# A change to a kernel

A Trainium2 kernel in Tile. Each change is traced through the code before it is run; then its result is given, and at the end why.

## The inputs

From the reference program:

~~~python
D_MODEL = 1024
BATCH = 1
SEQ = 256
DEPTH = 2
RMS_EPS = 1e-6
SSD_WIDTH = D_MODEL
SSD_HEAD_DIM = 64
SSD_HEADS = SSD_WIDTH // SSD_HEAD_DIM
SSD_GROUPS = 2
SSD_HEADS_PER_GROUP = SSD_HEADS // SSD_GROUPS
SSD_STATE = 64
SSD_CONV = 4
SSD_CHUNK = 128
SSD_CONV_DIM = SSD_WIDTH + 2 * SSD_GROUPS * SSD_STATE
GLA_HEADS = 8
GLA_VALUE_WIDTH = D_MODEL
GLA_KEY_WIDTH = D_MODEL // 2
GLA_HEAD_K = GLA_KEY_WIDTH // GLA_HEADS
GLA_HEAD_V = GLA_VALUE_WIDTH // GLA_HEADS
GLA_GATE_RANK = 16
GLA_GATE_NORMALIZER = 16.0
GLA_CHUNK = 64
EVEN_SPLITS = (SSD_WIDTH, SSD_CONV_DIM, SSD_HEADS, GLA_KEY_WIDTH, GLA_KEY_WIDTH, GLA_VALUE_WIDTH, GLA_GATE_RANK, GLA_VALUE_WIDTH)
EVEN_IN_WIDTH = sum(EVEN_SPLITS)
EVEN_MIX_WIDTH = SSD_WIDTH + GLA_VALUE_WIDTH
MOBA_HEADS = 16
MOBA_HEAD_DIM = 64
MOBA_WIDTH = MOBA_HEADS * MOBA_HEAD_DIM
MOBA_BLOCK = 256
MOBA_TOPK = 3
MOBA_Q_CHUNK = 32
ODD_IN_WIDTH = 4 * MOBA_WIDTH
N_EVEN = (DEPTH + 1) // 2
N_ODD = DEPTH // 2
def setup_inputs(seed: int = 0) -> dict:
    key = jax.random.key(seed)
    ks = jax.random.split(key, 20)
    nrm = jax.random.normal
    f32 = jnp.float32
    dt_init = jnp.exp(jax.random.uniform(ks[6], (N_EVEN, SSD_HEADS), f32, np.log(1e-3), np.log(1e-1)))
    return {
        'x': nrm(ks[0], (BATCH, SEQ, D_MODEL), f32),
        'even_norm': 1.0 + 0.02 * nrm(ks[1], (N_EVEN, D_MODEL), f32),
        'even_w_in': nrm(ks[2], (N_EVEN, D_MODEL, EVEN_IN_WIDTH), f32) * D_MODEL ** -0.5,
        'even_conv_w': nrm(ks[3], (N_EVEN, SSD_CONV, SSD_CONV_DIM), f32) * SSD_CONV ** -0.5,
        'even_conv_b': 0.02 * nrm(ks[4], (N_EVEN, SSD_CONV_DIM), f32),
        'even_a_log': jnp.log(jax.random.uniform(ks[5], (N_EVEN, SSD_HEADS), f32, 1.0, 16.0)),
        'even_dt_bias': dt_init + jnp.log(-jnp.expm1(-dt_init)),
        'even_d_skip': 1.0 + 0.1 * nrm(ks[7], (N_EVEN, SSD_HEADS), f32),
        'even_ssd_norm': 1.0 + 0.02 * nrm(ks[8], (N_EVEN, SSD_WIDTH), f32),
        'even_gate_w2': nrm(ks[9], (N_EVEN, GLA_GATE_RANK, GLA_KEY_WIDTH), f32) * GLA_GATE_RANK ** -0.5,
        'even_gate_b': 0.1 * nrm(ks[10], (N_EVEN, GLA_KEY_WIDTH), f32),
        'even_gla_norm': 1.0 + 0.02 * nrm(ks[11], (N_EVEN, GLA_HEAD_V), f32),
        'even_w_out': nrm(ks[12], (N_EVEN, EVEN_MIX_WIDTH, D_MODEL), f32) * EVEN_MIX_WIDTH ** -0.5,
        'odd_norm': 1.0 + 0.02 * nrm(ks[13], (N_ODD, D_MODEL), f32),
        'odd_w_in': nrm(ks[14], (N_ODD, D_MODEL, ODD_IN_WIDTH), f32) * D_MODEL ** -0.5,
        'odd_w_out': nrm(ks[15], (N_ODD, MOBA_WIDTH, D_MODEL), f32) * MOBA_WIDTH ** -0.5,
        'final_norm': 1.0 + 0.02 * nrm(ks[16], (D_MODEL,), f32),
    }
def setup_inputs(seed=0):
    import zlib
    import numpy as np
    out = dict(_drawn_inputs(seed))
    spreads = {}
    factors = {'even_conv_b': 4.038,
     'even_ssd_norm': 5.808,
     'even_gate_b': 3.917,
     'even_gla_norm': 7.981,
     'odd_norm': 8.0,
     'final_norm': 2.857}
    for name, (base, spread) in spreads.items():
        noise = np.random.default_rng([zlib.crc32(name.encode()), seed]).standard_normal(out[name].shape)
        drawn = base * np.exp(spread * noise) if base else spread * noise
        out[name] = jnp.asarray(drawn.astype(out[name].dtype))
    for name, factor in factors.items():
        out[name] = (out[name] * factor).astype(out[name].dtype)
    return out
~~~

## The kernel

This version passes the check below. Parts that the changes do not touch are left out, as marked.

~~~python
import heapq
import numpy as np
import concourse.bass as bass
import concourse.tile as tile
from concourse import mybir
from concourse._compat import with_exitstack
F32 = mybir.dt.float32
F32R = mybir.dt.float32r
AF = mybir.ActivationFunctionType
ALU = mybir.AluOpType
AX = mybir.AxisListType
P = 128
T = 256
D = 1024
KB = D // P
EPS = 1e-6
NEG = -1e30
NW = 7
NWARM = 20
CUTS_A0 = tuple((k, 1) for k in range(8))
AHEAD = 4
DL = {"ss": 1350, "rb": 5000, "gt": 1500, "ac": 7300, "act": 2600, "lg": 2150, "ln": 2250, "cb": 12400,
      "pair0": 11900, "pair1": 9700, "gla0": 650, "glagap": 3650, "gla1": 3350, "gla2": 8700, "r2": 10000,
      "turn": 4150, "rb1": 4000, "at0": 2600, "at2": 4350, "at3": 1800, "gqk": 250}
ORDER_A = (8, 9, "a1", 0, 10, 1, 11, 2, 14, 3, 13, 5, 12, 4, 15, 16, 6, "a3", 7, 17, "a2", "a4")
GLA_NEEDS = ("a3", "a3", "a4", "a4")
C_EN, C_SN, C_ON = 0, 8, 16
C_CW, C_CB, C_GB, C_DS, C_GN = 24, 64, 74, 78, 86
C_DTB, C_AL = 87, 103
C_N = 119
M_ID, M_TRI, M_MASK, M_SEL = 0, 128, 384, 768
M_N = 784
@with_exitstack
def trunk(ctx, tc, xT_d, x_d, cst_d, mat_d, gw2_d, fn_d, wa_d, wb_d, wc_d, wv_d, wp_d, wf_d, out_d):
    nc = tc.nc
    V, S, G, TE = nc.vector, nc.scalar, nc.gpsimd, nc.tensor
    cpool = ctx.enter_context(tc.tile_pool(name="consts", bufs=1))
    wraw = ctx.enter_context(tc.tile_pool(name="wraw", bufs=4))
    whi = ctx.enter_context(tc.tile_pool(name="whi", bufs=NW))
    wlo = ctx.enter_context(tc.tile_pool(name="wlo", bufs=NW))
    big = ctx.enter_context(tc.tile_pool(name="big", bufs=1))
    tmp = ctx.enter_context(tc.tile_pool(name="tmp", bufs=2))
    sm = ctx.enter_context(tc.tile_pool(name="sm", bufs=2))
    psg = ctx.enter_context(tc.tile_pool(name="psg", bufs=4, space=bass.MemoryType.PSUM))
    psm = ctx.enter_context(tc.tile_pool(name="psm", bufs=4, space=bass.MemoryType.PSUM))
    ctx.enter_context(tc.manual_schedule(engines={mybir.EngineType.PE}))
    def pg(name):
        return psg.tile([P, 512], F32, name=name, tag="g")
    def pm(name):
        return psm.tile([P, 512], F32, name=name, tag="m")
    def fetch(src, kbs, cols, name):
        raw = wraw.tile([P, kbs, cols], F32, name="r_" + name, tag="raw")
        nc.sync.dma_start(raw, src)
        return raw
    def split(raw, kbs, cols, name):
        hi = whi.tile([P, kbs, cols], F32R, name="h_" + name, tag="hi")
        lo = wlo.tile([P, kbs, cols], F32R, name="l_" + name, tag="lo")
        S.activation(hi, raw, AF.Copy)
        V.tensor_sub(lo, raw, hi.bitcast(F32))
        return hi, lo
    pieces, index, got, raws = [], {}, [], []
    def plan(key, src, kbs, cols):
        index[key] = len(pieces)
        pieces.append((key, src, kbs, cols))
    def prefetch(end):
        for j in range(len(got), min(len(pieces), end)):
            k_, src, kbs, cols = pieces[j]
            name = "_".join(str(q_) for q_ in k_)
            if j >= len(raws):
                raws.append(fetch(src, kbs, cols, name))
            got.append(split(raws[j], kbs, cols, name))
    def need(key, oldest=None):
        i = index[key]
        prefetch(max(i + 1, min(i + AHEAD, index[oldest or key] + NW)))
        return got[i]
    def plan_tm(name, src):
        for q_ in range(4):
            plan((name, q_), src[:, 2 * q_:2 * q_ + 2, :], 2, src.shape[2])
    for k0, n_ in CUTS_A0:
        plan(("a0", k0), wa_d[0][:, k0:k0 + n_, :], n_, 416)
    for j in ORDER_A:
        if isinstance(j, str):
            plan_tm(j, wa_d[int(j[1])])
        else:
            plan(("b", j), wb_d[j], KB, P)
    for j in range(18, 26):
        plan(("b", j), wb_d[j], KB, P)
    for n in range(2):
        plan_tm(f"c1{n}", wc_d[n, 1])
    for n in range(2):
        plan_tm(f"c0{n}", wc_d[n, 0])
    for n in range(2):
        plan_tm(f"v{n}", wv_d[n])
    for j in range(24):
        plan(("p", j), wp_d[j], KB, P)
    for n in range(2):
        plan_tm(f"f{n}", wf_d[n])
    clock = {"now": 0.0, "seq": 0}
    waiting = []
    def spend(ns):
        clock["now"] += ns
    def spawn(gen, delay=0.0):
        clock["seq"] += 1
        heapq.heappush(waiting, (clock["now"] + delay, clock["seq"], gen))
    def step():
        _, _, gen = heapq.heappop(waiting)
        try:
            spawn(gen, next(gen))
        except StopIteration:
            pass
    def due():
        while waiting and waiting[0][0] <= clock["now"]:
            step()
    def drain():
        while waiting:
            clock["now"] = max(clock["now"], waiting[0][0])
            step()
    def mm(out, lhsT, rhs, start=True, stop=True):
        m, n = lhsT.shape[-1], 1
        for d_ in rhs.shape[1:]:
            n *= d_
        TE.matmul(out, lhsT, rhs, start=start, stop=stop)
        spend(max(m / 1.2, n / 2.4) if lhsT.dtype == F32R else 2 * max(m / 1.2, n / 1.2))
    def tr(out, in_):
        TE.transpose(out, in_, ident)
        spend(107)
    def mm3(ps, ahi, alo, bhi, blo, first, last):
        mm(ps, ahi, bhi, first, False)
        mm(ps, ahi, blo, False, False)
        mm(ps, alo, bhi, False, last)
        due()
    warm = cpool.tile([P, T], F32R, name="warm")
    V.memset(warm.bitcast(F32), 0.0)
    wps = pm("warmp")
    for _ in range(NWARM):
        TE.matmul(wps[:, 0:T], warm[:, 0:P], warm, start=True, stop=True)
    xT = big.tile([P, KB, T], F32, name="xT", tag="xT")
    cst = cpool.tile([P, C_N], F32, name="cst")
    mat = cpool.tile([P, M_N], F32, name="mat")
    gw2 = cpool.tile([16, 512], F32, name="gw2")
    nc.scalar.dma_start(cst, cst_d)
    j = 0
    for k0, n_ in CUTS_A0:
        nc.sync.dma_start(xT[:, k0:k0 + n_, :], xT_d[:, k0:k0 + n_, :])
        for k_, src, kbs, cols in pieces[j:j + (1 if j < len(CUTS_A0) - 1 else 3)]:
            raws.append(fetch(src, kbs, cols, "_".join(str(q_) for q_ in k_)))
        j += 1
    nc.sync.dma_start(mat, mat_d)
    nc.sync.dma_start(gw2, gw2_d)
    ident = mat[:, M_ID:M_ID + P]
    tri = [mat[:, M_TRI + P * i:M_TRI + P * i + P] for i in range(2)]
    mask = mat[:, M_MASK:M_MASK + 3 * P]
    ones = cpool.tile([P, 1], F32, name="ones")
    mhalf = cpool.tile([P, 2], F32, name="mhalf")
    V.memset(ones, 1.0)
    V.memset(mhalf, -0.5)
    scanm = big.tile([P, 16, 64], F32, name="scanm", tag="s3")
    G.memset(scanm, 1.0)
    G.memset(scanm[:, :, 0:1], 0.0)
    hhi = big.tile([P, KB, T], F32R, name="hhi", tag="hhi")
    hlo = big.tile([P, KB, T], F32R, name="hlo", tag="hlo")
    xsq = big.tile([P, KB, T], F32, name="xsq", tag="y")
    kb = 0
    for i, n_ in enumerate(n_ for _, n_ in CUTS_A0):
        for kb in range(kb, kb + n_):
            en = cst[:, C_EN + kb:C_EN + kb + 1]
            if kb % 2:
                S.activation(hhi[:, kb, :], xT[:, kb, :], AF.Copy, scale=en)
            else:
                V.tensor_scalar(hhi[:, kb, :], xT[:, kb, :], en, None, op0=ALU.mult)
            V.scalar_tensor_tensor(hlo[:, kb, :], xT[:, kb, :], en, hhi[:, kb, :].bitcast(F32),
                                   op0=ALU.mult, op1=ALU.subtract)
        kb += 1
        prefetch(i + 1)
    for k4 in range(4):
        sq, src = xsq[:, 2 * k4:2 * k4 + 2, :], xT[:, 2 * k4:2 * k4 + 2, :]
        if k4 % 2:
            S.activation(sq, src, AF.Square)
        else:
            G.tensor_tensor(sq, src, src, op=ALU.mult)
    for a, b, n_ in ((0, 2, 2), (4, 6, 2), (0, 4, 2), (0, 1, 1)):
        G.tensor_tensor(xsq[:, a:a + n_, :], xsq[:, a:a + n_, :], xsq[:, b:b + n_, :], op=ALU.add)
    def rms_from_sum(ss, n, width, name):
        v = sm.tile([P, n], F32, name=name + "_v", tag=name + "_v")
        r = sm.tile([P, n], F32, name=name, tag=name)
        V.tensor_scalar(v, ss, 1.0 / width, EPS, op0=ALU.mult, op1=ALU.add)
        G.tensor_tensor(r, v, mhalf[:, 0:n], op=ALU.pow)
        return r
    def colsum(sq, name):
        ps = pm(name)
        for tt in range(2):
            mm(ps[:, tt:tt + 1], sq[:, tt * P:tt * P + P], ones)
        return ps
    def row_bcast(cols, name):
        ps = pm(name)
        for tt, c in enumerate(cols):
            tr(ps[:, tt * P:tt * P + P], c.to_broadcast([P, P]))
        return ps
    rb = cpool.tile([P, T], F32, name="rb")
    rhalf, rsq, rsv, rsh = (cpool.tile([P, 2], F32, name=n_) for n_ in ("rhalf", "rsq", "rsv", "rsh"))
    env = {}
    v = big.tile([P, 2, D], F32, name="v", tag="v")
    gs = big.tile([P, 2, D], F32, name="gs", tag="gs")
    dtr = sm.tile([P, 2, 16], F32, name="dtr", tag="dtr", bufs=1)
    glr = sm.tile([P, 2, 16], F32, name="glr", tag="glr", bufs=1)
    def tm_evac(c, tt, ps):
        r = env["rcol"][:, tt:tt + 1]
        lo, hi = c * 416 - 32, c * 416 + 416 - 32
        if c == 0:
            V.scalar_tensor_tensor(dtr[:, tt, :], ps[:, 0:16], r, cst[:, C_DTB:C_DTB + 16], op0=ALU.mult, op1=ALU.add)
            V.tensor_scalar(glr[:, tt, :], ps[:, 16:32], r, None, op0=ALU.mult)
        vlo, vhi = max(lo, 0), min(hi, D)
        if vhi > vlo:
            S.activation(v[:, tt, vlo:vhi], ps[:, vlo - lo:vhi - lo], AF.Copy, scale=rsq[:, tt:tt + 1])
        glo, ghi = max(lo - D, 0), hi - D
        if ghi > glo:
            n = ghi - glo
            th = tmp.tile([P, 416], F32, name=f"gth{c}_{tt}", tag="t2")
            src = ps[:, glo + D - lo:ghi + D - lo]
            S.activation(th[:, 0:n], src, AF.Tanh, scale=rhalf[:, tt:tt + 1])
            V.scalar_tensor_tensor(gs[:, tt, glo:ghi], th[:, 0:n], 1.0, src, op0=ALU.add, op1=ALU.mult)
    def gemm_tm(name, hi8, lo8, cols, outs, cuts=((0, 2), (2, 2), (4, 2), (6, 2))):
        for q_, (k0, n_) in enumerate(cuts):
            hi, lo = need((name, k0 if name == "a0" else q_))
            for tt in range(2):
                for j in range(n_):
                    kb = k0 + j
                    mm3(outs[tt][:, 0:cols], hi8[:, kb, tt * P:tt * P + P], lo8[:, kb, tt * P:tt * P + P],
                        hi[:, j, :], lo[:, j, :], kb == 0, kb == KB - 1)
    def gemm_a(c):
        ps = [pg(f"pa{c}_{tt}") for tt in range(2)]
        cuts = CUTS_A0 if c == 0 else ((0, 2), (2, 2), (4, 2), (6, 2))
        gemm_tm(f"a{c}", hhi, hlo, 416, ps, cuts)
        return ps
    def gemm_fm(key, hi8, lo8, name):
        hi, lo = need(key)
        ps = pg(name)
        for kb in range(KB):
            mm3(ps[:, 0:T], hi[:, kb, :], lo[:, kb, :], hi8[:, kb, :], lo8[:, kb, :], kb == 0, kb == KB - 1)
        return ps[:, 0:T]
    def gemm_b(blk):
        return gemm_fm(("b", blk), hhi, hlo, f"pb{blk}")
    def st(name):
        return sm.tile([P, 2, 16], F32, name=name, tag=name, bufs=1)
    na, se, sd, s1, s2, sp, mx, dt, dta = (st(n) for n in ("na", "se", "sd", "s1", "s2", "sp", "mx", "dt", "dta"))
    cwh = cpool.tile([P, 50], F32, name="cwh")
    ea = cpool.tile([P, 16], F32, name="ea")
    acs = st("acs")
    acT = cpool.tile([16, T], F32, name="acT")
    ahl = cpool.tile([P, T], F32R, name="ahl")
    sel = cpool.tile([P, 16], F32R, name="sel")
    G.memset(ahl.bitcast(F32), 0.0)
    glT = cpool.tile([16, T], F32, name="glT")
    gab = big.tile([P, 4, T], F32, name="gab", tag="s0")
    gmn = big.tile([P, 4, T], F32, name="gmn", tag="s1")
    gcs = big.tile([P, 16, 64], F32, name="gcs", tag="s2")
    flat = lambda a: a.rearrange("p a b -> p (a b)")
    def co_first(ps):
        env["rcol"] = rcol = rms_from_sum(colsum(xsq[:, 0, :], "ss1")[:, 0:2], 2, D, "rcol")
        V.tensor_scalar(rhalf, rcol, 0.5, None, op0=ALU.mult)
        V.tensor_tensor(rsq, rcol, rcol, op=ALU.mult)
        V.tensor_scalar(rsv, rsq, 1.0 / P, None, op0=ALU.mult)
        V.tensor_scalar(rsh, rsq, 0.5, None, op0=ALU.mult)
        V.tensor_scalar(cwh, cst[:, C_CW:C_CW + 50], 0.5, None, op0=ALU.mult)
        S.activation(ea, cst[:, C_AL:C_AL + 16], AF.Exp)
        for tt in range(2):
            tm_evac(0, tt, ps[tt])
        yield DL["rb"]
        S.activation(rb, row_bcast([rcol[:, tt:tt + 1] for tt in range(2)], "rbp")[:, 0:T], AF.Copy)
        env["rb"] = True
        V.scalar_tensor_tensor(na, dtr, -1.0, dtr, op0=ALU.mult, op1=ALU.min)
        S.activation(se, na, AF.Exp)
        V.tensor_scalar(sd, se, 2.0, None, op0=ALU.add)
        V.reciprocal(sd, sd)
        V.tensor_tensor(s1, se, sd, op=ALU.mult)
        V.tensor_tensor(s2, s1, s1, op=ALU.mult)
# ... lines 277 to 279 left out
        V.scalar_tensor_tensor(sp, sp, 1.0, s1, op0=ALU.add, op1=ALU.mult)
        V.tensor_scalar(mx, dtr, 0.0, None, op0=ALU.max)
        V.scalar_tensor_tensor(dt, sp, 2.0, mx, op0=ALU.mult, op1=ALU.add)
# ... lines 283 to 285 left out
        for tt in range(2):
# ... lines 287 to 290 left out
        for tt in range(2):
# ... lines 292 to 298 left out
        for tt in range(2):
# ... lines 300 to 312 left out
        S.activation(gab, gab, AF.Exp, scale=-1.0)
        S.activation(gab, gab, AF.Ln, bias=1.0)
        yield DL["ln"]
        V.tensor_sub(gmn, gmn, gab)
        V.tensor_tensor_scan(flat(gcs), flat(scanm), flat(gmn), 0.0, op0=ALU.mult, op1=ALU.add)
        env["gcs"] = True
    xs = big.tile([P, KB, T], F32, name="xs", tag="xT")
    bc = big.tile([P, 2, T], F32, name="bc", tag="bc")
    pads = []
    for i in range(2):
        pd = cpool.tile([P, T + 4], F32, name=f"pad{i}")
        G.memset(pd[:, 0:4], 0.0)
        pads.append(pd)
    def co_conv(blk, ps):
# ... lines 327 to 330 left out
        u = tmp.tile([P, T], F32, name=f"cu{blk}", tag="t1a")
# ... lines 332 to 335 left out
        th = tmp.tile([P, T], F32, name=f"cth{blk}", tag="t1b")
        S.activation(th, u, AF.Tanh)
        dst = xs[:, blk, :] if blk < 8 else bc[:, blk - 8, :]
        V.scalar_tensor_tensor(dst, th, 1.0, u, op0=ALU.add, op1=ALU.mult)
# ... lines 340 to 344 left out
    y = big.tile([P, KB, T], F32, name="y", tag="y")
    def co_cb():
        yield DL["cb"]
        for g in range(2):
            r = slice(64 * g, 64 * g + 64)
            ps = pm(f"cb{g}")
            mm(ps[:, 0:T], bc[r, 0, 0:P], bc[r, 1, :])
            mm(ps[:, T:T + P], bc[r, 0, P:T], bc[r, 1, P:T])
            sb = big.tile([P, 3 * P], F32, name=f"cbT{g}", tag=f"cbT{g}")
            S.activation(sb, ps[:, 0:3 * P], AF.Copy)
            cbT.append(sb)
    def co_pair(blk):
        yield DL["pair0"]
        tp = pm(f"xtp{blk}")
        for tt in range(2):
            tr(tp[:, tt * P:tt * P + P], xs[:, blk, tt * P:tt * P + P])
        xdt = tmp.tile([P, 2, 2, 64], F32, name=f"xdt{blk}", tag="t1c")
        V.tensor_tensor(xdt, tp[:, 0:T].rearrange("p (a b c) -> p a b c", a=2, b=2),
                        dt[:, :, 2 * blk:2 * blk + 2][:, :, :, None].to_broadcast([P, 2, 2, 64]), op=ALU.mult)
        e = tmp.tile([P, 2, 3, P], F32, name=f"e{blk}", tag="t3")
# ... lines 365 to 372 left out
        S.activation(ef, ef, AF.Exp, scale=-1.0)
# ... lines 374 to 380 left out
        rows = [slice(64 * j, 64 * j + 64) for j in range(2)]
# ... lines 382 to 387 left out
    q = big.tile([P, 4, T], F32, name="q", tag="obhi")
    k = big.tile([P, 4, T], F32, name="k", tag="oblo")
# ... lines 390 to 392 left out
    def co_gla_qk():
# ... lines 394 to 396 left out
        e1 = big.tile([P, 16, 64], F32, name="e1", tag="s0")
        e2 = big.tile([P, 16, 64], F32, name="e2", tag="s1")
        e3 = big.tile([P, 16, 64], F32, name="e3", tag="s3")
        e4 = big.tile([P, 16, 64], F32, name="e4", tag="s4")
        dl = cpool.tile([P, 4, 4], F32, name="dl")
        V.tensor_tensor(e2, gcs, gcs[:, :, 32:33].to_broadcast(full), op=ALU.subtract)
        V.tensor_tensor(e4, gcs[:, :, 63:64].to_broadcast(full), gcs, op=ALU.subtract)
        S.activation(e1, e2, AF.Exp, scale=1.0 / 16)
        S.activation(e2, e2, AF.Exp, scale=-1.0 / 16)
        S.activation(e3, gcs, AF.Exp, scale=1.0 / 16)
        S.activation(e4, e4, AF.Exp, scale=1.0 / 16)
        S.activation(dl.rearrange("p a b -> p (a b)"), gcs[:, :, 63], AF.Exp, scale=1.0 / 16)
        env["gla"] = (e1, e2, e3, e4, dl)
        V.scalar_tensor_tensor(e1, qf, 0.125, e1, op0=ALU.mult, op1=ALU.mult)
        V.scalar_tensor_tensor(e3, qf, 0.125, e3, op0=ALU.mult, op1=ALU.mult)
        V.tensor_tensor(e2, kf, e2, op=ALU.mult)
        V.tensor_tensor(e4, kf, e4, op=ALU.mult)
        qs = big.tile([P, 4, 2, 64], F32, name="qs", tag="qs")
        ks = big.tile([P, 4, 2, 64], F32, name="ks", tag="ks")
# ... lines 416 to 422 left out
        env["ob"] = tuple(big.tile([P, KB, T], F32R, name=n_, tag=n_) for n_ in ("obhi", "oblo"))
        env["gqk"] = True
    def co_gla_pair(b):
        e1, e2, e3, e4, dl = env["gla"]
        qs, ks = env["qs"], env["ks"]
        rows = [slice(64 * j, 64 * j + 64) for j in range(2)]
        heads = [2 * b, 2 * b + 1]
        sps = [pm(f"gs{h}") for h in heads]
        blkv = lambda a, r, c0, n: a[r, 4 * b + c0:4 * b + c0 + n, :].rearrange("p a b -> p (a b)")
        for sp_, r in zip(sps, rows):
            mm(sp_[:, 0:P], blkv(e2, r, 0, 2), blkv(e1, r, 0, 2))
        for sp_, r in zip(sps, rows):
            mm(sp_[:, P:2 * P], ks[r, b, :, :].rearrange("p a b -> p (a b)"),
               qs[r, b, :, :].rearrange("p a b -> p (a b)"))
        for sp_, r in zip(sps, rows):
# ... lines 438 to 442 left out
        for h, sp_ in zip(heads, sps):
            sT = tmp.tile([P, 3, P], F32, name=f"sT{h}", tag="t1d")
# ... lines 445 to 451 left out
        for h, sT in zip(heads, sTs):
# ... lines 453 to 457 left out
            sq = tmp.tile([P, T], F32, name=f"osq{h}", tag="t1e")
            ss = sm.tile([P, 2], F32, name=f"oss{h}", tag="oss")
# ... lines 460 to 462 left out
            rr = sm.tile([P, 2], F32, name=f"rr{h}", tag="rr")
# ... lines 464 to 467 left out
            ob = tmp.tile([P, T], F32, name=f"ob{h}", tag="t1f")
            for tt in range(2):
                V.scalar_tensor_tensor(ob[:, tt * P:tt * P + P], op[:, tt * P:tt * P + P], rr[:, tt:tt + 1],
                                       gs[:, tt, vc], op0=ALU.mult, op1=ALU.mult)
            obs.append(ob)
        yield DL["gla2"]
        obhi, oblo = env["ob"]
        gn = cst[:, C_GN:C_GN + 1]
        for h, ob in zip(heads, obs):
            tp = pm(f"obt{h}")
            for tt in range(2):
                tr(tp[:, tt * P:tt * P + P], ob[:, tt * P:tt * P + P])
            S.activation(obhi[:, h, :], tp[:, 0:T], AF.Copy, scale=gn)
            V.scalar_tensor_tensor(oblo[:, h, :], tp[:, 0:T], gn, obhi[:, h, :].bitcast(F32),
                                   op0=ALU.mult, op1=ALU.subtract)
    def co_gla():
        for b in range(4):
            while "gqk" not in env or any(f"a{c}" not in env for c in range(1, int(GLA_NEEDS[b][1]) + 1)):
                yield 200
            yield DL["gla0"] if b == 0 else DL["glagap"]
            spawn(co_gla_pair(b))
    ps = gemm_a(0)
    spawn(co_first(ps), DL["ss"])
    spawn(co_gla())
    due()
    for blk in ORDER_A:
        if isinstance(blk, str):
            ps = gemm_a(int(blk[1]))
            for tt in range(2):
                tm_evac(int(blk[1]), tt, ps[tt])
            env[blk] = True
            continue
        ps = gemm_b(blk)
        if blk < 10:
            spawn(co_conv(blk, ps))
            due()
        else:
            S.activation((q if blk < 14 else k)[:, (blk - 10) % 4, :], ps, AF.Copy)
            env["nqk"] = env.get("nqk", 0) + 1
            if env["nqk"] == 8:
                spawn(co_gla_qk())
    x1 = big.tile([P, 2, D], F32, name="x1", tag="xT")
    nc.scalar.dma_start(x1, x_d)
    ylate = {}
    acc = cpool.tile([P, T], F32, name="yacc")
    def gate_block(b, ps):
        u = tmp.tile([P, T], F32, name=f"zu{b}", tag="t1a")
        V.scalar_tensor_tensor(u, ps, 0.5, rb, op0=ALU.mult, op1=ALU.mult)
        th = tmp.tile([P, T], F32, name=f"zth{b}", tag="t1b")
        S.activation(th, u, AF.Tanh)
        V.scalar_tensor_tensor(th, th, 1.0, u, op0=ALU.add, op1=ALU.mult)
        V.tensor_tensor(y[:, b, :], y[:, b, :], th, op=ALU.mult)
        sq = tmp.tile([P, T], F32, name=f"ysq{b}", tag="t1g")
        S.activation(sq, y[:, b, :], AF.Square)
        if b == 0:
            G.tensor_copy(acc, sq)
        else:
            G.tensor_tensor(acc, acc, sq, op=ALU.add)
    for b in range(KB):
        gate_block(b, gemm_b(18 + b))
    drain()
    obhi, oblo = env["ob"]
    yhi = big.tile([P, KB, T], F32R, name="yhi", tag="v")
    ylo = big.tile([P, KB, T], F32R, name="ylo", tag="gs")
    for b in range(KB):
        sn = cst[:, C_SN + b:C_SN + b + 1]
        S.activation(yhi[:, b, :], y[:, b, :], AF.Copy, scale=sn)
        V.scalar_tensor_tensor(ylo[:, b, :], y[:, b, :], sn, yhi[:, b, :].bitcast(F32),
                               op0=ALU.mult, op1=ALU.subtract)
    def co_r2():
        yield DL["r2"]
        env["r2"] = rms_from_sum(colsum(acc, "ss2")[:, 0:2], 2, D, "r2")
    spawn(co_r2())
    for n in range(2):
        ps = [pg(f"pc1_{n}_{tt}") for tt in range(2)]
        gemm_tm(f"c1{n}", obhi, oblo, 512, ps)
        cs = slice(512 * n, 512 * n + 512)
        for tt in range(2):
            V.tensor_tensor(x1[:, tt, cs], x1[:, tt, cs], ps[tt], op=ALU.add)
    def part(ps, name, hi8, lo8, tt, kbs, oldest=None):
        for kb in kbs:
            hi, lo = need((name, kb // 2), oldest)
            mm3(ps, hi8[:, kb, tt * P:tt * P + P], lo8[:, kb, tt * P:tt * P + P], hi[:, kb % 2, :], lo[:, kb % 2, :],
                kb == 0, kb == KB - 1)
    def gemm_tt(name, hi8, lo8, tag):
        for tt in range(2):
            ps = pg(f"{tag}{tt}")
            part(ps, name, hi8, lo8, tt, range(KB), (name, 0) if tt == 0 else None)
            yield tt, ps
    ssn = sm.tile([P, 2, 2], F32, name="ssn", tag="ssn", bufs=1)
    h1hi = big.tile([P, KB, T], F32R, name="h1hi", tag="hhi")
    h1lo = big.tile([P, KB, T], F32R, name="h1lo", tag="hlo")
    def co_turn(tt, n):
        yield DL["turn"]
        tp = pm(f"htp{tt}{n}")
        for j in range(4):
            tr(tp[:, j * P:j * P + P], x1[:, tt, 512 * n + j * P:512 * n + j * P + P])
        for j in range(4):
            kb = 4 * n + j
            on = cst[:, C_ON + kb:C_ON + kb + 1]
            S.activation(h1hi[:, kb, tt * P:tt * P + P], tp[:, j * P:j * P + P], AF.Copy, scale=on)
            V.scalar_tensor_tensor(h1lo[:, kb, tt * P:tt * P + P], tp[:, j * P:j * P + P], on,
                                   h1hi[:, kb, tt * P:tt * P + P].bitcast(F32), op0=ALU.mult, op1=ALU.subtract)
    r1 = cpool.tile([P, 2], F32, name="r1")
    rq = cpool.tile([P, 2], F32, name="rq")
    rb1 = cpool.tile([P, T], F32, name="rb1")
    def co_norm():
        s = sm.tile([P, 2], F32, name="sn", tag="sn")
        V.tensor_tensor(s, ssn[:, :, 0], ssn[:, :, 1], op=ALU.add)
        V.tensor_scalar(s, s, 1.0 / D, EPS, op0=ALU.mult, op1=ALU.add)
        G.tensor_tensor(r1, s, mhalf, op=ALU.pow)
        V.tensor_scalar(rq, r1, -0.125, None, op0=ALU.mult)
        env["r1"] = True
        yield DL["rb1"]
        S.activation(rb1, row_bcast([r1[:, tt:tt + 1] for tt in range(2)], "rb1p")[:, 0:T], AF.Copy)
    for n in range(2):
        cs = slice(512 * n, 512 * n + 512)
        for tt, ps in gemm_tt(f"c0{n}", yhi, ylo, f"pc0{n}"):
            r2 = env["r2"]
            V.scalar_tensor_tensor(x1[:, tt, cs], ps, r2[:, tt:tt + 1], x1[:, tt, cs], op0=ALU.mult, op1=ALU.add)
            jk = tmp.tile([P, 512], F32, name=f"j{n}{tt}", tag="t2")
            S.activation(jk, x1[:, tt, cs], AF.Square, accum_out=ssn[:, tt, n:n + 1])
            spawn(co_turn(tt, n))
            due()
    spawn(co_norm())
    va = big.tile([P, 2, D], F32, name="va", tag="y")
    for n in range(2):
        for tt, ps in gemm_tt(f"v{n}", h1hi, h1lo, f"pv{n}"):
            S.activation(va[:, tt, 512 * n:512 * n + 512], ps, AF.Copy, scale=r1[:, tt:tt + 1])
            due()
    oghi = big.tile([P, KB, T], F32R, name="oghi", tag="obhi")
    oglo = big.tile([P, KB, T], F32R, name="oglo", tag="oblo")
    rows = [slice(64 * j, 64 * j + 64) for j in range(2)]
    halves = ((0, slice(0, P)), (1, slice(P, 3 * P)))
    def co_attn(pr, qt, kt, ops):
        yield DL["at0"]
        sps = [pm(f"as{pr}_{j}") for j in range(2)]
        for j, r in enumerate(rows):
            mm(sps[j][:, 0:P], qt[0][r, 0:P], kt[0][r, 0:P])
        for i, (a_, b_) in enumerate(((1, 1), (1, 2), (2, 1))):
            for j, r in enumerate(rows):
                mm(sps[j][:, P:3 * P], qt[a_][r, :], kt[b_][r, :], i == 0, i == 2)
        pts = [tmp.tile([P, 3 * P], F32, name=f"pt{pr}_{j}", tag="t1d") for j in range(2)]
        for j in range(2):
            pt = pts[j]
            nm = sm.tile([P, 2], F32, name=f"nm{pr}_{j}", tag="nm")
            sme = sm.tile([P, 2], F32, name=f"sme{pr}_{j}", tag="sme")
            for tt, cs in halves:
                V.tensor_tensor_reduce(out=pt[:, cs], in0=sps[j][:, cs], in1=mask[:, cs], scale=rq[:, tt:tt + 1],
                                       scalar=3e38, op0=ALU.add, op1=ALU.min, accum_out=nm[:, tt:tt + 1])
                S.activation(pt[:, cs], pt[:, cs], AF.Exp, scale=-1.0, bias=nm[:, tt:tt + 1],
                             accum_out=sme[:, tt:tt + 1])
            V.reciprocal(sme, sme)
            for tt, cs in halves:
                V.tensor_scalar(pt[:, cs], pt[:, cs], sme[:, tt:tt + 1], None, op0=ALU.mult)
        yield DL["at2"]
        pTs = []
        for j in range(2):
            tp = pm(f"ptp{pr}_{j}")
            for i in range(3):
                tr(tp[:, i * P:i * P + P], pts[j][:, i * P:i * P + P])
            pT = tmp.tile([P, 3 * P], F32, name=f"pT{pr}_{j}", tag="t3")
            S.activation(pT, tp[:, 0:3 * P], AF.Copy)
            pTs.append(pT)
        yield DL["at3"]
        hc = [slice(64 * (2 * pr + j), 64 * (2 * pr + j) + 64) for j in range(2)]
        for j, r in enumerate(rows):
            mm(ops[r, 0:T], va[:, 0, hc[j]], pTs[j][:, 0:T], True, False)
        for j, r in enumerate(rows):
            mm(ops[r, P:T], va[:, 1, hc[j]], pTs[j][:, T:3 * P], False, True)
        while ("z", pr) not in env:
            yield 300
        og = tmp.tile([P, T], F32, name=f"og{pr}", tag="t1f")
        V.tensor_tensor(og, ops[:, 0:T], env[("z", pr)], op=ALU.mult)
        S.activation(oghi[:, pr, :], og, AF.Copy)
        V.tensor_sub(oglo[:, pr, :], og, oghi[:, pr, :].bitcast(F32))
    for pr in range(8):
        qk = []
        for i in range(2):
            ps = gemm_fm(("p", 3 * pr + i), h1hi, h1lo, f"pp{pr}_{i}")
            t_ = tmp.tile([P, T], F32, name=f"qk{pr}_{i}", tag=("t1a", "t1c")[i])
            n_ = (P, T)[i]
            hi = big.tile([P, n_], F32R, name=f"qkh{pr}_{i}", tag=(("cbT0", "cbT1"), ("qs", "ks"))[i][pr % 2])
            lo = big.tile([P, n_], F32R, name=f"qkl{pr}_{i}", tag=(("s3", "s4"), ("bc", "gs"))[i][pr % 2])
            if i == 0:
                S.activation(t_[:, 0:P], ps[:, 0:P], AF.Copy)
                S.activation(hi, ps[:, P:T], AF.Copy)
                V.tensor_sub(lo, ps[:, P:T], hi.bitcast(F32))
            else:
                V.tensor_tensor(t_, ps, rb1, op=ALU.mult)
                S.activation(hi, t_, AF.Copy)
                V.tensor_sub(lo, t_, hi.bitcast(F32))
            qk.append((t_, hi, lo))
        ops = pm(f"ao{pr}")
        spawn(co_attn(pr, *qk, ops))
        ps = gemm_fm(("p", 3 * pr + 2), h1hi, h1lo, f"pp{pr}_2")
        th = tmp.tile([P, T], F32, name=f"mth{pr}", tag="t1b")
        zs = tmp.tile([P, T], F32, name=f"zs{pr}", tag="t1e")
        V.scalar_tensor_tensor(zs, ps, 0.5, rb1, op0=ALU.mult, op1=ALU.mult)
        S.activation(th, zs, AF.Tanh)
        V.scalar_tensor_tensor(zs, th, 1.0, zs, op0=ALU.add, op1=ALU.mult)
        env[("z", pr)] = zs
    fnb = big.tile([P, D], F32, name="fnb", tag="s2")
    nc.scalar.dma_start(fnb, fn_d.to_broadcast([P, D]))
    ssf = sm.tile([P, 2, 3], F32, name="ssf", tag="ssf", bufs=1)
    def add_res(c0, c1, tt, ps, i):
        cs = slice(c0, c1)
        V.tensor_tensor(x1[:, tt, cs], x1[:, tt, cs], ps, op=ALU.add)
        jk = tmp.tile([P, 512], F32, name=f"jf{c0}{tt}", tag="t2")
        S.activation(jk[:, 0:c1 - c0], x1[:, tt, cs], AF.Square, accum_out=ssf[:, tt, i:i + 1])
    def scale_w(c0, c1, tt):
        V.tensor_tensor(x1[:, tt, c0:c1], x1[:, tt, c0:c1], fnb[:, c0:c1], op=ALU.mult)
    def finish(tt, s, last):
        rv = sm.tile([P, 2], F32, name=f"rv{tt}", tag="rv")
        V.tensor_scalar(rv[:, 0:1], last, 1.0 / D, s, op0=ALU.mult, op1=ALU.add)
        G.tensor_tensor(rv[:, 1:2], rv[:, 0:1], mhalf[:, 0:1], op=ALU.pow)
        r = rv[:, 1:2]
        o = big.tile([P, D], F32, name=f"o{tt}", tag=f"s{tt}")
        S.activation(o[:, 0:512], x1[:, tt, 0:512], AF.Copy, scale=r)
        nc.scalar.dma_start(out_d[tt * P:tt * P + P, 0:512], o[:, 0:512])
        V.tensor_scalar(o[:, 512:D], x1[:, tt, 512:D], r, None, op0=ALU.mult)
        nc.sync.dma_start(out_d[tt * P:tt * P + P, 512:D], o[:, 512:D])
    pf = {(n, tt): pg(f"pf{n}_{tt}") for n in range(2) for tt in range(2)}
    lead = range(KB - 1)
    part(pf[0, 0], "f0", oghi, oglo, 0, lead, ("f0", 0))
    part(pf[0, 1], "f0", oghi, oglo, 1, lead)
    part(pf[1, 0], "f1", oghi, oglo, 0, lead, ("f0", 3))
    drain()
    sf = sm.tile([P, 2], F32, name="sf", tag="sf", bufs=1)
    for n in range(2):
        part(pf[n, 0], f"f{n}", oghi, oglo, 0, (KB - 1,), ("f0", 3))
        add_res(512 * n, 512 * n + 512, 0, pf[n, 0], n)
        scale_w(512 * n, 512 * n + 512, 0)
    V.tensor_scalar(sf[:, 0:1], ssf[:, 0, 0:1], 1.0 / D, EPS, op0=ALU.mult, op1=ALU.add)
    finish(0, sf[:, 0:1], ssf[:, 0, 1:2])
    part(pf[0, 1], "f0", oghi, oglo, 1, (KB - 1,), ("f0", 3))
    add_res(0, 512, 1, pf[0, 1], 0)
    scale_w(0, 512, 1)
    for i, ps in enumerate((pf[1, 1], pm("pflast"))):
        for kb in range(KB):
            hi, lo = need(("f1", kb // 2), ("f1", 0) if i == 0 else None)
            c = slice(256 * i, 256 * i + 256)
            mm3(ps[:, 0:256], oghi[:, kb, P:T], oglo[:, kb, P:T], hi[:, kb % 2, c], lo[:, kb % 2, c],
                kb == 0, kb == KB - 1)
        with tc.high_priority():
            add_res(512 + 256 * i, 768 + 256 * i, 1, ps[:, 0:256], 1 + i)
        scale_w(512 + 256 * i, 768 + 256 * i, 1)
        if i == 0:
            V.tensor_tensor(sf[:, 1:2], ssf[:, 1, 0:1], ssf[:, 1, 1:2], op=ALU.add)
            V.tensor_scalar(sf[:, 1:2], sf[:, 1:2], 1.0 / D, EPS, op0=ALU.mult, op1=ALU.add)
    finish(1, sf[:, 1:2], ssf[:, 1, 2:3])
def _pack(inp):
# ... lines 720 to 727 left out
    def tile_kc(w):
        m = w.reshape(-1, KB, P, 2, 512).transpose(3, 0, 2, 1, 4)
        return np.ascontiguousarray(m)
# ... lines 731 to 738 left out
    cst[:, C_GN] = a["even_gla_norm"][0]
    cst[:, C_DTB:C_DTB + 16] = a["even_dt_bias"][0][None, :]
    cst[:, C_AL:C_AL + 16] = a["even_a_log"][0][None, :]
    i = np.arange(P)
    mat = np.zeros((P, M_N), f)
    mat[:, M_ID:M_ID + P] = np.eye(P, dtype=f)
    mat[:, M_TRI:M_TRI + P] = -(i[:, None] > i[None, :]).astype(f)
    mat[:, M_TRI + P:M_TRI + 2 * P] = (i[:, None] <= i[None, :]).astype(f)
    low = np.where(i[None, :] <= i[:, None], 0.0, NEG).astype(f)
    mat[:, M_MASK:M_MASK + P] = low
    mat[:, M_MASK + 2 * P:M_MASK + 3 * P] = low
# ... lines 750 to 753 left out
    return {
# ... lines 755 to 757 left out
        "mat": mat,
        "gw2": np.ascontiguousarray(a["even_gate_w2"][0]),
        "fn": a["final_norm"].reshape(1, D),
        "wa": tile_cols(np.concatenate([dtw, gl, vw, gw], axis=1), 416),
# ... lines 762 to 767 left out
_ORDER = ["xT", "x", "cst", "mat", "gw2", "fn", "wa", "wb", "wc", "wv", "wp", "wf"]
def kernel(**inputs):
    import concourse.bacc as bacc
    from concourse.bass_utils import run_bass_kernel_spmd
    arrays = {"in_" + n: v for n, v in _pack(inputs).items()}
    nc = bacc.Bacc("TRN2", target_bir_lowering=False, num_devices=1)
    args = [nc.dram_tensor("in_" + n, arrays["in_" + n].shape, F32, kind="ExternalInput").ap() for n in _ORDER]
    args.append(nc.dram_tensor("out", (T, D), F32, kind="ExternalOutput").ap())
    with tile.TileContext(nc) as tc:
        trunk(tc, *args)
    r = run_bass_kernel_spmd(nc, [arrays], core_ids=[0])
    return r.results[0]["out"].reshape(1, T, D)
~~~

## The check

Each version is built for the chip and then run in the instruction-level simulator with its race detector on. The run must end, and the outputs must be finite and agree with the reference within bounds. A version can fail by a data race, a semaphore race, a deadlock, NaN or inf, wrong values, a read of memory that it has not written, or a refusal by the build. The simulator fills memory that was never written with NaN and refuses most reads of bytes that still belong to an earlier tile. Tile gives a tile its slot at its first write; tiles of one tag take their slots in the order in which the code first writes them, while other ready work may be reordered; a deadlock over slots is found when the kernel is built.

## Change 1, to the kernel above

~~~diff
--- before.py
+++ after.py
@@ -21,7 +21,7 @@
 AHEAD = 4
 DL = {"ss": 1350, "rb": 5000, "gt": 1500, "ac": 7300, "act": 2600, "lg": 2150, "ln": 2250, "cb": 12400,
       "pair0": 11900, "pair1": 9700, "gla0": 650, "glagap": 3650, "gla1": 3350, "gla2": 8700, "r2": 10000,
-      "turn": 4150, "rb1": 4000, "at0": 2600, "at2": 4350, "at3": 1800, "gqk": 250}
+      "turn": 4150, "rb1": 4000, "at0": 2600, "at2": 5000, "at1": 3700, "at3": 1800, "gqk": 250}
 ORDER_A = (8, 9, "a1", 0, 10, 1, 11, 2, 14, 3, 13, 5, 12, 4, 15, 16, 6, "a3", 7, 17, "a2", "a4")
 GLA_NEEDS = ("a3", "a3", "a4", "a4")
 C_EN, C_SN, C_ON = 0, 8, 16
@@ -91,8 +91,9 @@
         plan_tm(f"c0{n}", wc_d[n, 0])
     for n in range(2):
         plan_tm(f"v{n}", wv_d[n])
-    for j in range(24):
-        plan(("p", j), wp_d[j], KB, P)
+    for g in range(4):
+        for j in (0, 1, 3, 4, 2, 5):
+            plan(("p", 6 * g + j), wp_d[6 * g + j], KB, P)
     for n in range(2):
         plan_tm(f"f{n}", wf_d[n])
     clock = {"now": 0.0, "seq": 0}
@@ -129,7 +130,7 @@
         mm(ps, ahi, blo, False, False)
         mm(ps, alo, bhi, False, last)
         due()
-    warm = cpool.tile([P, T], F32R, name="warm")
+    warm = big.tile([P, T], F32R, name="warm", tag="s0")
     V.memset(warm.bitcast(F32), 0.0)
     wps = pm("warmp")
     for _ in range(NWARM):
@@ -137,7 +138,7 @@
     xT = big.tile([P, KB, T], F32, name="xT", tag="xT")
     cst = cpool.tile([P, C_N], F32, name="cst")
     mat = cpool.tile([P, M_N], F32, name="mat")
-    gw2 = cpool.tile([16, 512], F32, name="gw2")
+    gw2 = big.tile([16, 512], F32, name="gw2", tag="s4")
     nc.scalar.dma_start(cst, cst_d)
     j = 0
     for k0, n_ in CUTS_A0:
@@ -599,74 +600,86 @@
     oglo = big.tile([P, KB, T], F32R, name="oglo", tag="oblo")
     rows = [slice(64 * j, 64 * j + 64) for j in range(2)]
     halves = ((0, slice(0, P)), (1, slice(P, 3 * P)))
-    def co_attn(pr, qt, kt, ops):
+    def co_attn(g, qks):
+        prs = (2 * g, 2 * g + 1)
         yield DL["at0"]
-        sps = [pm(f"as{pr}_{j}") for j in range(2)]
-        for j, r in enumerate(rows):
-            mm(sps[j][:, 0:P], qt[0][r, 0:P], kt[0][r, 0:P])
-        for i, (a_, b_) in enumerate(((1, 1), (1, 2), (2, 1))):
+        sps = {}
+        for pr, (qt, kt) in zip(prs, qks):
             for j, r in enumerate(rows):
-                mm(sps[j][:, P:3 * P], qt[a_][r, :], kt[b_][r, :], i == 0, i == 2)
-        pts = [tmp.tile([P, 3 * P], F32, name=f"pt{pr}_{j}", tag="t1d") for j in range(2)]
-        for j in range(2):
-            pt = pts[j]
-            nm = sm.tile([P, 2], F32, name=f"nm{pr}_{j}", tag="nm")
-            sme = sm.tile([P, 2], F32, name=f"sme{pr}_{j}", tag="sme")
-            for tt, cs in halves:
-                V.tensor_tensor_reduce(out=pt[:, cs], in0=sps[j][:, cs], in1=mask[:, cs], scale=rq[:, tt:tt + 1],
-                                       scalar=3e38, op0=ALU.add, op1=ALU.min, accum_out=nm[:, tt:tt + 1])
-                S.activation(pt[:, cs], pt[:, cs], AF.Exp, scale=-1.0, bias=nm[:, tt:tt + 1],
-                             accum_out=sme[:, tt:tt + 1])
-            V.reciprocal(sme, sme)
-            for tt, cs in halves:
-                V.tensor_scalar(pt[:, cs], pt[:, cs], sme[:, tt:tt + 1], None, op0=ALU.mult)
+                sps[pr, j] = pm(f"as{pr}_{j}")
+                mm(sps[pr, j][:, 0:P], qt[0][r, 0:P], kt[0][r, 0:P])
+            for i, (a_, b_) in enumerate(((1, 1), (1, 2), (2, 1))):
+                for j, r in enumerate(rows):
+                    mm(sps[pr, j][:, P:3 * P], qt[a_][r, :], kt[b_][r, :], i == 0, i == 2)
+        ptb = big.tile([P, 4, 3 * P], F32, name=f"pt{g}", tag="v")
+        pts, pTs = {(pr, j): ptb[:, 2 * n + j, :] for n, pr in enumerate(prs) for j in range(2)}, {}
+        for pr in prs:
+            for j in range(2):
+                sp_ = sps[pr, j]
+                pt = pts[pr, j]
+                nm = sm.tile([P, 2], F32, name=f"nm{pr}_{j}", tag="nm")
+                sme = sm.tile([P, 2], F32, name=f"sme{pr}_{j}", tag="sme")
+                for tt, cs in halves:
+                    V.tensor_tensor_reduce(out=pt[:, cs], in0=sp_[:, cs], in1=mask[:, cs], scale=rq[:, tt:tt + 1],
+                                           scalar=3e38, op0=ALU.add, op1=ALU.min, accum_out=nm[:, tt:tt + 1])
+                    S.activation(pt[:, cs], pt[:, cs], AF.Exp, scale=-1.0, bias=nm[:, tt:tt + 1],
+                                 accum_out=sme[:, tt:tt + 1])
+                V.reciprocal(sme, sme)
+                for tt, cs in halves:
+                    V.tensor_scalar(pt[:, cs], pt[:, cs], sme[:, tt:tt + 1], None, op0=ALU.mult)
         yield DL["at2"]
-        pTs = []
-        for j in range(2):
-            tp = pm(f"ptp{pr}_{j}")
-            for i in range(3):
-                tr(tp[:, i * P:i * P + P], pts[j][:, i * P:i * P + P])
-            pT = tmp.tile([P, 3 * P], F32, name=f"pT{pr}_{j}", tag="t3")
-            S.activation(pT, tp[:, 0:3 * P], AF.Copy)
-            pTs.append(pT)
-        yield DL["at3"]
-        hc = [slice(64 * (2 * pr + j), 64 * (2 * pr + j) + 64) for j in range(2)]
-        for j, r in enumerate(rows):
-            mm(ops[r, 0:T], va[:, 0, hc[j]], pTs[j][:, 0:T], True, False)
-        for j, r in enumerate(rows):
-            mm(ops[r, P:T], va[:, 1, hc[j]], pTs[j][:, T:3 * P], False, True)
-        while ("z", pr) not in env:
+        for n, pr in enumerate(prs):
+            pTb = big.tile([P, 2, 3 * P], F32, name=f"pT{pr}", tag=f"s{n}")
+            for j in range(2):
+                tp = pm(f"ptp{pr}_{j}")
+                for i in range(3):
+                    tr(tp[:, i * P:i * P + P], pts[pr, j][:, i * P:i * P + P])
+                pTs[pr, j] = pTb[:, j, :]
+                S.activation(pTs[pr, j], tp[:, 0:3 * P], AF.Copy)
+            yield DL["at1"] if pr == prs[0] else DL["at3"]
+        ops = pm(f"ao{g}")
+        for n, pr in enumerate(prs):
+            hc = [slice(64 * (2 * pr + j), 64 * (2 * pr + j) + 64) for j in range(2)]
+            for j, r in enumerate(rows):
+                mm(ops[r, n * T:n * T + T], va[:, 0, hc[j]], pTs[pr, j][:, 0:T], True, False)
+            for j, r in enumerate(rows):
+                mm(ops[r, n * T + P:n * T + T], va[:, 1, hc[j]], pTs[pr, j][:, T:3 * P], False, True)
+        while ("z", prs[1]) not in env:
             yield 300
-        og = tmp.tile([P, T], F32, name=f"og{pr}", tag="t1f")
-        V.tensor_tensor(og, ops[:, 0:T], env[("z", pr)], op=ALU.mult)
-        S.activation(oghi[:, pr, :], og, AF.Copy)
-        V.tensor_sub(oglo[:, pr, :], og, oghi[:, pr, :].bitcast(F32))
-    for pr in range(8):
-        qk = []
-        for i in range(2):
-            ps = gemm_fm(("p", 3 * pr + i), h1hi, h1lo, f"pp{pr}_{i}")
-            t_ = tmp.tile([P, T], F32, name=f"qk{pr}_{i}", tag=("t1a", "t1c")[i])
-            n_ = (P, T)[i]
-            hi = big.tile([P, n_], F32R, name=f"qkh{pr}_{i}", tag=(("cbT0", "cbT1"), ("qs", "ks"))[i][pr % 2])
-            lo = big.tile([P, n_], F32R, name=f"qkl{pr}_{i}", tag=(("s3", "s4"), ("bc", "gs"))[i][pr % 2])
-            if i == 0:
-                S.activation(t_[:, 0:P], ps[:, 0:P], AF.Copy)
-                S.activation(hi, ps[:, P:T], AF.Copy)
-                V.tensor_sub(lo, ps[:, P:T], hi.bitcast(F32))
-            else:
-                V.tensor_tensor(t_, ps, rb1, op=ALU.mult)
-                S.activation(hi, t_, AF.Copy)
-                V.tensor_sub(lo, t_, hi.bitcast(F32))
-            qk.append((t_, hi, lo))
-        ops = pm(f"ao{pr}")
-        spawn(co_attn(pr, *qk, ops))
-        ps = gemm_fm(("p", 3 * pr + 2), h1hi, h1lo, f"pp{pr}_2")
-        th = tmp.tile([P, T], F32, name=f"mth{pr}", tag="t1b")
-        zs = tmp.tile([P, T], F32, name=f"zs{pr}", tag="t1e")
-        V.scalar_tensor_tensor(zs, ps, 0.5, rb1, op0=ALU.mult, op1=ALU.mult)
-        S.activation(th, zs, AF.Tanh)
-        V.scalar_tensor_tensor(zs, th, 1.0, zs, op0=ALU.add, op1=ALU.mult)
-        env[("z", pr)] = zs
+        for n, pr in enumerate(prs):
+            og = tmp.tile([P, T], F32, name=f"og{pr}", tag="t1f")
+            V.tensor_tensor(og, ops[:, n * T:n * T + T], env[("z", pr)], op=ALU.mult)
+            S.activation(oghi[:, pr, :], og, AF.Copy)
+            V.tensor_sub(oglo[:, pr, :], og, oghi[:, pr, :].bitcast(F32))
+    for g in range(4):
+        qks = []
+        for pr in (2 * g, 2 * g + 1):
+            qk = []
+            for i in range(2):
+                ps = gemm_fm(("p", 3 * pr + i), h1hi, h1lo, f"pp{pr}_{i}")
+                t_ = tmp.tile([P, T], F32, name=f"qk{pr}_{i}", tag=("t1a", "t1c")[i])
+                n_ = (P, T)[i]
+                hi = big.tile([P, n_], F32R, name=f"qkh{pr}_{i}", tag=(("cbT0", "cbT1"), ("qs", "ks"))[i][pr % 2])
+                lo = big.tile([P, n_], F32R, name=f"qkl{pr}_{i}", tag=(("s3", "s4"), ("bc", "gs"))[i][pr % 2])
+                if i == 0:
+                    S.activation(t_[:, 0:P], ps[:, 0:P], AF.Copy)
+                    S.activation(hi, ps[:, P:T], AF.Copy)
+                    V.tensor_sub(lo, ps[:, P:T], hi.bitcast(F32))
+                else:
+                    V.tensor_tensor(t_, ps, rb1, op=ALU.mult)
+                    S.activation(hi, t_, AF.Copy)
+                    V.tensor_sub(lo, t_, hi.bitcast(F32))
+                qk.append((t_, hi, lo))
+            qks.append(qk)
+        spawn(co_attn(g, qks))
+        for pr in (2 * g, 2 * g + 1):
+            ps = gemm_fm(("p", 3 * pr + 2), h1hi, h1lo, f"pp{pr}_2")
+            th = tmp.tile([P, T], F32, name=f"mth{pr}", tag="t1b")
+            zs = tmp.tile([P, T], F32, name=f"zs{pr}", tag=("t1e", "t1g")[pr % 2])
+            V.scalar_tensor_tensor(zs, ps, 0.5, rb1, op0=ALU.mult, op1=ALU.mult)
+            S.activation(th, zs, AF.Tanh)
+            V.scalar_tensor_tensor(zs, th, 1.0, zs, op0=ALU.add, op1=ALU.mult)
+            env[("z", pr)] = zs
     fnb = big.tile([P, D], F32, name="fnb", tag="s2")
     nc.scalar.dma_start(fnb, fn_d.to_broadcast([P, D]))
     ssf = sm.tile([P, 2, 3], F32, name="ssf", tag="ssf", bufs=1)
@@ -688,19 +701,19 @@
         V.tensor_scalar(o[:, 512:D], x1[:, tt, 512:D], r, None, op0=ALU.mult)
         nc.sync.dma_start(out_d[tt * P:tt * P + P, 512:D], o[:, 512:D])
     pf = {(n, tt): pg(f"pf{n}_{tt}") for n in range(2) for tt in range(2)}
-    lead = range(KB - 1)
+    lead, rest = range(KB - 2), (KB - 2, KB - 1)
     part(pf[0, 0], "f0", oghi, oglo, 0, lead, ("f0", 0))
     part(pf[0, 1], "f0", oghi, oglo, 1, lead)
     part(pf[1, 0], "f1", oghi, oglo, 0, lead, ("f0", 3))
     drain()
     sf = sm.tile([P, 2], F32, name="sf", tag="sf", bufs=1)
     for n in range(2):
-        part(pf[n, 0], f"f{n}", oghi, oglo, 0, (KB - 1,), ("f0", 3))
+        part(pf[n, 0], f"f{n}", oghi, oglo, 0, rest, ("f0", 3))
         add_res(512 * n, 512 * n + 512, 0, pf[n, 0], n)
         scale_w(512 * n, 512 * n + 512, 0)
     V.tensor_scalar(sf[:, 0:1], ssf[:, 0, 0:1], 1.0 / D, EPS, op0=ALU.mult, op1=ALU.add)
     finish(0, sf[:, 0:1], ssf[:, 0, 1:2])
-    part(pf[0, 1], "f0", oghi, oglo, 1, (KB - 1,), ("f0", 3))
+    part(pf[0, 1], "f0", oghi, oglo, 1, rest, ("f0", 3))
     add_res(0, 512, 1, pf[0, 1], 0)
     scale_w(0, 512, 1)
     for i, ps in enumerate((pf[1, 1], pm("pflast"))):
~~~

### Trace

1. The diff, hunk by hunk.
 - `DL`: "at2" 4350 to 5000, new "at1" 3700.
 - `plan`: the 24 "p" pieces are planned per group as 0, 1, 3, 4, 2, 5 (tags raw, hi, lo).
 - `warm` moves from `cpool` to `big` tag "s0".
 - `gw2` moves from `cpool` to `big` tag "s4".
 - `co_attn` handles two pairs. It uses four "m" banks for scores, `ptb` on tag "v", `pTb` on "s0"/"s1", and one bank `ops` for both pairs.
 - The pair loop becomes four groups. `zs` alternates "t1e"/"t1g".
 - The tail: `lead` is kb 0..5 and `rest` is kb 6, 7, over the seven hi/lo slots.

2. Delays. "at1" is read in `yield DL["at1"] if pr == prs[0] else DL["at3"]`, and both keys exist. The values move only the emission point, which step 8 uses.

3. Piece order. Group 0 calls `gemm_fm` with keys 0, 1 (pr 0), 3, 4 (pr 1), then 2, 5. Group 3 uses 18, 19, 21, 22, 20, 23. Both match the plan, and `wp_d[6 * g + j]` carries the same number as its key. `need` therefore always advances by one piece, prefetching to i+4, and no older piece is revisited. The ring closes.

4. `warm` on "s0". Slot order is warm, gab, e1, pT0, pT2, pT4, pT6, o0. Does `gab` overwrite `warm` too early? The 20 warm-up matmuls stand first on PE, before every matmul that leads to `gab`, and Tile makes the slot's next writer depend on those reads. Its 1 KiB fits a slot sized by `gab` at 4*256*4 = 4096 bytes.

5. `gw2` on "s4". Order is gw2, e4, then the odd-pair `qkl`. The DMA is the first write. The matmul that reads `gw2` is in the left-out part of `co_first`. `e4`'s first write is `V.tensor_tensor(e4, gcs[:, :, 63:64]...)`, which needs `gcs`, scanned from `gmn` and `gab` at the end of `co_first`. The gate projection therefore comes first by data, if its only reader is there; no printed line reads `gw2` later. 2048 bytes sit in a 4096-byte slot. The `cpool` total falls by 3 KiB and no new tag appears, so space shrinks.

6. Scores. Per group: `sps[pr, j] = pm(...)` four times, exactly the four "m" slots. Does another live "m" tile block them? `ops` is not taken before the scores. For g=0 the earlier holders are `rb1p` and `htp`, read by ScalarE/VectorE copies that need no later PE work. For g>0 they are `ptp` and `ao{g-1}`. The old holders' readers are `S.activation(pTs...)` and the `og` multiply, neither waiting on group g. Each bank opens columns 0:P with start and stop, then P:3P with start at i == 0; the second start clears only bits of a finished group, as the Trainium skill states for `first_mm`, which clears bits and not data.

7. `ptb`, [P, 4, 384] F32 = 6144 bytes on "v", where `v` is 8192. The previous tenant is `yhi`, last read by the c0 gemms, ahead on PE. For g=1 the previous tenant is pt0, last read by group 0's transposes, also ahead. Index `2 * n + j` gives 0..3; `halves` covers 0:128 and 128:384, so every column is written before `tr` reads it. Operands are one PSUM and one SBUF tensor, legal on VectorE. `nm` and `sme` rotate over two slots, four per group; tile 2 waits for the reads of tile 0, which depend on no PE work ahead.

8. PE order across groups, by the clock. One projection gemm spends 8*3*106.7 = 2560. `co_attn(g)` starts 2600 after its spawn, and the two z gemms give 5120, so the scores of g are emitted inside the second z gemm, before the q gemm of g+1. This matters because "t1a", "t1c" (two slots, both full in a group), "cbT0", "s3", "qs", "bc" and their odd partners have no spare. Their readers precede the next writers' matmuls on PE, so no cycle forms. The rest of the attention: 2133 for scores, 5000, 642, 3700, 642, 1800, 2560, ending near 19100 after the spawn, about 20700 with rounding to mm3 steps. A group lasts 15360 + 2133 + 1284 + 2560 = 21337. Group g is finished before group g+1's scores at 21337 + 2600.

9. `pTb`, [P, 2, 384] = 3072 bytes on "s0" for n=0 and "s1" for n=1. Earlier tenants e1 and e2 are read by `co_gla_pair`, emitted before the `drain()`. pT2 waits for group 0's value matmuls, already emitted. o0 and o1 come after the last `drain()`. The first bank `ptp{pr}_0` waits for the VectorE read of `as`, which depends on nothing later.

10. One bank for two pairs. For n=0: `ops[0:64, 0:256]` start, `ops[64:128, 0:256]` start, then 128:256 of each half accumulates. Could a start wipe an open sum? The two halves are different quadrants, which the Trainium skill calls independent. For n=1 the start on 256:512 clears the bits of the whole bank, but n=0 has no further matmul and its data stays. Then 384:512 accumulates onto bits set by its own start. The values hold. `og` reads `n * T:n * T + T`, the matching half.

11. z. `while ("z", prs[1]) not in env` suffices, since pair 2g is written first. Each of "t1e" and "t1g" takes one `zs` per group over two slots. The `ysq` tenant is the same [P, T].

12. Tail. `lead` reads oghi kb 0..5, so pair 5's `og` must be emitted first. Group 2 ends about 20700 after its spawn, while the loop ends beyond 21337 + 5120. kb 6, 7 come after `drain()`. Ring: number f0_0..f1_3 as 0..7. The third `part` needs 4..6 with oldest 3 and prefetches to 8; piece 7 takes slot 0, whose kb 0, 1 uses are over. `rest` needs pieces 3 and 7, both resident. The last loop uses 4..7. kb 0 starts and kb 7 stops each `pf`.

13. Weighing. No fault was met. The riskiest new access is the shared `ops` bank, closed by pair n=0's last matmul preceding pair n=1's start. Next is the single-slot reuse of q/k tiles, closed by 2600 being less than 5120. The left-out readers of `gw2` leave a small doubt. The forecast is that the version passes.

Verdict before the run: it passes the check (chance of passing: 88 in 100).

### Result

The version passed the check. It also gave the right result on a Trainium2 chip.

## Why change 1 passed

A near version read memory that it had not written, or went out of bounds:

~~~text
RuntimeError: Attempt to read data for sbuf tensor oghi_2712 (id: 420) accessed memory that's potentially conflicting with
  - obhi_1404 (line 424, id: 213)
~~~

From that version to this one:

~~~diff
--- before.py
+++ after.py
@@ -702,5 +702,5 @@
         nc.sync.dma_start(out_d[tt * P:tt * P + P, 512:D], o[:, 512:D])
     pf = {(n, tt): pg(f"pf{n}_{tt}") for n in range(2) for tt in range(2)}
-    lead = range(KB - 1)
+    lead, rest = range(KB - 2), (KB - 2, KB - 1)
     part(pf[0, 0], "f0", oghi, oglo, 0, lead, ("f0", 0))
     part(pf[0, 1], "f0", oghi, oglo, 1, lead)
@@ -709,10 +709,10 @@
     sf = sm.tile([P, 2], F32, name="sf", tag="sf", bufs=1)
     for n in range(2):
-        part(pf[n, 0], f"f{n}", oghi, oglo, 0, (KB - 1,), ("f0", 3))
+        part(pf[n, 0], f"f{n}", oghi, oglo, 0, rest, ("f0", 3))
         add_res(512 * n, 512 * n + 512, 0, pf[n, 0], n)
         scale_w(512 * n, 512 * n + 512, 0)
     V.tensor_scalar(sf[:, 0:1], ssf[:, 0, 0:1], 1.0 / D, EPS, op0=ALU.mult, op1=ALU.add)
     finish(0, sf[:, 0:1], ssf[:, 0, 1:2])
-    part(pf[0, 1], "f0", oghi, oglo, 1, (KB - 1,), ("f0", 3))
+    part(pf[0, 1], "f0", oghi, oglo, 1, rest, ("f0", 3))
     add_res(0, 512, 1, pf[0, 1], 0)
     scale_w(0, 512, 1)
~~~

The easiest break was the tail: `lead` is emitted before `drain()`, and it reads `oghi` and `oglo`. A group of two pairs now writes slices `2*g` and `2*g+1` together at the end of `co_attn`. After group 3 is spawned, only two z gemms (2 x 2560 = 5120 ns) come before the `lead` parts. Its own waits alone are 2600 + 5000 + 3700 + 1800 = 13100 ns, while the first `lead` part would reach kb 6 by 5120 + 2133 + 6 x 640 + 642 = 11735 ns, so slices 6 and 7 are written too late for it; by the same clock they come inside the third `lead` part, shortly before `drain()`. Group 2 ends about 20700 ns after its spawn, within the 21337 ns of one group, so slices 0 to 5 exist. `lead, rest = range(KB - 2), (KB - 2, KB - 1)` reads just those before `drain()` and leaves 6 and 7 for after it.

The near version kept `lead = range(KB - 1)`, so `part(pf[0, 0], ...)` reads kb 6 ahead of its writer. `oghi` sits on tag "obhi", whose earlier tenant is `obhi`; the message names that pair, and kb 6 is the slice, since its reads are the only ones that the diff moves behind `drain()`. In the kernel before change 1, `range(KB - 1)` was safe because pair 6 had its own coroutine and only pair 7 was late.

The rule comes from the code's emission order and the message: the read must be emitted after the write.

The trace in hindsight. Step 12 decided it: `lead` takes kb 0 to 5, group 2 is done in time, and kb 6 and 7 follow `drain()`. Recounted: 2560 per projection, 2133 for scores, 1284 for transposes, 2560 for values, 21337 per group, and 19077 plus five roundings of up to 320, about 20700; the f0/f1 ring also holds. Step 13 ranked the shared `ops` bank above the tail, where the near version broke. Step 5 rested on the left-out reader of `gw2`; the right result in simulator and on the chip settles that doubt for this schedule, and that of the second start in `ops`.

To carry over. When work units are merged so that several output slices are written late together, check that every consumer emitted before the final drain leaves out all of the last unit's slices, not just the one left out before.
